# A change to a kernel

A Trainium2 kernel in Tile. Each change is traced through the code before it is run; then its result is given, and at the end why.

## The inputs

From the reference program:

~~~python
D_MODEL = 1024
BATCH = 1
SEQ = 256
DEPTH = 1
CHUNK = 64
Q_BLOCK = 128
SB_HEADS = 8
SB_HEAD_DIM = 64
SB_WIDTH = SB_HEADS * SB_HEAD_DIM
RW_HEADS = 8
RW_HEAD_DIM = 64
RW_WIDTH = RW_HEADS * RW_HEAD_DIM
W_LORA = 64
A_LORA = 64
G_LORA = 128
GN_EPS = RW_HEAD_DIM * 1e-5
N_BRANCH = 2
SB_COLS = 3 * SB_WIDTH
RW_COLS = 3 * RW_WIDTH + W_LORA + A_LORA + G_LORA
GATE_COLS = N_BRANCH * D_MODEL
IN_COLS = SB_COLS + RW_COLS + GATE_COLS
D_FF = ((8 * D_MODEL + 3 * 256 - 1) // (3 * 256)) * 256
RMS_EPS = 1e-6
MEM_LEN = 256
ATT_WIDTH = D_MODEL // 2
HEAD_DIM = 64
N_ATT_HEADS = ATT_WIDTH // HEAD_DIM
CONV_WIDTH = D_MODEL - ATT_WIDTH
CONV_K = 3
DILATED_PATTERNS = ((128, 1), (512, 4), (2048, 16))
N_MEM_HEADS = 4
MEM_HEAD_DIM = D_MODEL // N_MEM_HEADS
D_FF_2 = 4 * D_MODEL
NORM_EPS = 1e-6
NEG_INF = -1e30
IN_COLS_2 = 3 * ATT_WIDTH + 3 * CONV_WIDTH
_drawn_inputs = setup_inputs
def setup_inputs(seed=0):
    out = dict(first_inputs(seed))
    for name, value in second_inputs(seed + 1).items():
        if name != "x":
            out[name + "_2"] = value
    return out
def setup_inputs(seed=0):
    import zlib
    import numpy as np
    out = dict(_drawn_inputs(seed))
    spreads = {}
    factors = {'lnx_b': 4.558,
     'g_mix_2': 6.088,
     'g_attn_out_2': 8.0,
     'g_conv_out_2': 8.0,
     'g_xattn_2': 8.0,
     'g_mem_2': 8.0,
     'g_mlp_2': 7.439,
     'g_final_2': 2.725}
    for name, (base, spread) in spreads.items():
        noise = np.random.default_rng([zlib.crc32(name.encode()), seed]).standard_normal(out[name].shape)
        drawn = base * np.exp(spread * noise) if base else spread * noise
        out[name] = __import__('jax').numpy.asarray(drawn.astype(out[name].dtype))
    for name, factor in factors.items():
        out[name] = (out[name] * factor).astype(out[name].dtype)
    return out
~~~

## The kernel

This version passes the check below. Parts that the changes do not touch are left out, as marked.

~~~python
import math
from contextlib import ExitStack
import concourse.bass as bass
import concourse.tile as tile
from concourse import mybir
from concourse._compat import with_exitstack
F32 = mybir.dt.float32
F32R = mybir.dt.float32r
BF16 = mybir.dt.bfloat16
AF = mybir.ActivationFunctionType
ALU = mybir.AluOpType
AX = mybir.AxisListType
PSUM = bass.MemoryType.PSUM
DRAM = bass.MemoryType.DRAM
P = 128
T = 256
D = 1024
KC = D // P
# ... lines 19 to 23 left out
NH = 8
NP = NH // 2
CH = 64
# ... lines 27 to 30 left out
VECS = [
    ("norm_mix_pre", 8), ("b_gate", 16), ("mu_rw", 14), ("a0", 4), ("k_k", 4), ("k_a", 4),
    ("r_k", 4), ("lnx_w", 4), ("lnx_b", 4), ("norm_mix_post", 8), ("norm_ffn_pre", 8),
    ("norm_ffn_post", 8), ("g_mix_2", 8), ("conv_w_2", 12), ("g_attn_out_2", 4),
    ("g_conv_out_2", 4), ("g_xattn_2", 8), ("g_mem_2", 8), ("g_mlp_2", 8), ("g_final_2", 8),
]
VOFF = {}
_o = 0
for _n, _c in VECS:
    VOFF[_n] = _o
# ... lines 41 to 47 stand in the diff
COFF = {}
_o = 0
for _n, _c in CONSTS:
    COFF[_n] = (_o, _c)
    _o += _c
NCST = _o
NRES = COFF["eyeT"][0]
WEIGHTS = {
    "w_rw": (1024, 1792), "w_sb": (1024, 1536), "w_gate": (1024, 2048), "w_sb_out": (512, 1024),
    "w_rw_out": (512, 1024), "w_o": (1024, 1024), "w_ffn_gate": (1024, FF),
# ... lines 58 to 61 left out
def slabs(rows, cols):
    out, off = [], 0
    for c in range(0, cols, 256):
        for k in range(0, rows // P, KS):
            m = min(KS, rows // P - k)
            out.append((off, k, m, c))
# ... lines 68 to 71 left out
class Net:
    def __init__(self, ctx, tc, io, dbg=None):
        self.tc, self.nc, self.io = tc, tc.nc, io
# ... lines 75 to 80 left out
        self.keep = pool("keep")
# ... lines 82 to 84 left out
        self.cst = self.keep.tile([P, NRES], F32, name="cst")
        self.vec = self.keep.tile([P, NVEC], F32, name="vec")
# ... lines 87 to 94 left out
    def c(self, name):
        o, n = COFF[name]
        return self.cst[:, o:o + n]
# ... lines 98 to 102 left out
    def v(self, name, i):
        o = VOFF[name] + i
        return self.vec[:, o:o + 1]
# ... lines 106 to 144 left out
    def group(self, name, g, xh, xl, tok=False, ps=None):
        ps = self.bank() if ps is None else ps
        for b in range(blocks(name)):
            self.block(ps, name, g, b, xh, xl, tok)
        return ps
# ... lines 150 to 158 left out
        return self.pmm.tile([P, 2, T], F32, tag="mm", name="mm")
    def block(self, ps, name, g, b, xh, xl, tok):
        per = blocks(name)
        self.fetch(AHEAD)
        which, i, (hi, lo, k0, m) = self.ready.pop(0)
# ... lines 164 to 166 left out
        for c in range(2):
            cc = slice(c * P, (c + 1) * P)
# ... lines 169 to 178 left out
    def ax(self, name):
        return self.pax.tile([P, 512], F32, tag="ax", name=name)
    def sx(self, name):
        return self.psx.tile([P, 512], F32, tag="sx", name=name)
    def mm(self, out, lhsT, rhs, start=True, stop=True):
        self.nc.tensor.matmul(out, lhsT, rhs, start=start, stop=stop, skip_group_check=True)
# ... lines 185 to 187 left out
    def rstd(self, pool, src, width, tag):
        return self.rstd_sum(pool, [self.squares(pool, src)], width, tag)
# ... lines 190 to 197 left out
    def rstd_sum(self, pool, parts, width, tag, square=None):
        ps = self.ax("ssum")
        for i, p in enumerate(parts):
            self.mm(ps[:, :T], self.ones, p, start=i == 0)
        lg = pool.tile([P, T], F32, tag="t1", name="lg", bufs=1)
        r = pool.tile([P, T], F32, tag=tag, name=tag)
        self.act(lg, ps[:, :T], AF.Ln, bias=self.eps, scale=1.0 / width)
        self.act(r, lg, AF.Exp, scale=-0.5)
        if square is not None:
            self.act(square, lg, AF.Exp, scale=-1.0)
        return r
    def rstd_tok(self, pool, acc, width):
        pr = self.ax("rtok")
        for t in range(2):
            self.mm(pr[:, t:t + 1], acc[:, t * P:(t + 1) * P], self.ones[:, 0:1], start=t == 0)
        rt = pool.tile([P, 2], F32, name="rt")
        self.act(rt, pr[:, 0:2], AF.Ln, bias=self.eps, scale=1.0 / width)
        self.act(rt, rt, AF.Exp, scale=-0.5)
        return rt
    def scaled(self, src, gname, hi, lo, first=0):
        for i, s in enumerate(src, first):
            for j in range(2):
                k, g = 2 * i + j, self.v(gname, 2 * i + j)
                self.nc.scalar.activation(hi[:, k, :], s[:, j, :], AF.Copy, scale=g)
                self.nc.vector.scalar_tensor_tensor(lo[:, k, :], s[:, j, :], g, hi[:, k, :].bitcast(F32),
                                                    op0=ALU.mult, op1=ALU.subtract)
    def squares(self, pool, src):
        acc = None
        for s in src:
            acc = self.sumsq(pool, s, acc)
        return self.folded(acc)
# ... lines 229 to 231 left out
    def folded(self, acc):
        self.nc.vector.tensor_add(acc[:, 0, :], acc[:, 0, :], acc[:, 1, :])
        return acc[:, 0, :]
    def normed(self, pool, src, r, gname, hi, lo):
        for i, s in enumerate(src):
            h = pool.tile([P, 2, T], F32, tag="t2", name="nh", bufs=self.t2)
            for j in range(2):
                self.nc.vector.scalar_tensor_tensor(
                    h[:, j, :], s[:, j, :], self.v(gname, 2 * i + j), r, op0=ALU.mult, op1=ALU.mult)
            self.split(h, hi[:, 2 * i:2 * i + 2, :], lo[:, 2 * i:2 * i + 2, :])
def pair(t):
    return t.rearrange("p (o t) -> p o t", o=1).to_broadcast([P, 2, T])
def pairs(t):
    return [t[:, i:i + 2, :] for i in range(0, t.shape[1], 2)]
@with_exitstack
def network(ctx, tc, io, out, dbg=None):
    nc = tc.nc
    n = Net(ctx, tc, io, dbg)
    keep = n.keep
    eps = keep.tile([P, 4], F32, name="eps")
    nc.vector.memset(eps[:, 0:1], EPS)
    nc.vector.memset(eps[:, 1:2], 1.0)
    nc.vector.memset(eps[:, 2:3], GN_EPS)
    nc.vector.memset(eps[:, 3:4], 10.0 * math.log(2.0))
    n.ones = keep.tile([P, P], F32, name="ones")
    nc.vector.memset(n.ones, 1.0)
# ... lines 258 to 265 stand in the diff
    for g in range(2, FF // 256):
        n.plan(("w_ffn_gate", [g]), ("w_ffn_up", [g]))
    n.plan(("w_ffn_down", range(4)), ("w_kv_mem_2", range(2, 4)))
    n.plan_together(*four("w_in_2"))
    n.plan(("w_in_2", range(4, 12)))
    n.plan_together(*four("w_out_2"), then=[("w_kv_mem_2", [4])])
# ... lines 272 to 278 left out
    tmp = ctx.enter_context(tc.tile_pool(name="tmp", bufs=1, reuse_waits="tile"))
    n.psum(ctx, mm=4, ax=4)
    res = ctx.enter_context(tc.tile_pool(name="res", bufs=1, reuse_waits="tile"))
    n.x = res.tile([P, KC, T], F32, name="x")
    nc.scalar.dma_start(n.x.rearrange("p c t -> p (c t)"), io["x"])
    with ExitStack() as mid:
        mem = mid.enter_context(tc.tile_pool(name="mem", bufs=1, reuse_waits="tile"))
        kT = mem.tile([P, KC, T], F32, name="kT")
        vm = mem.tile([P, 2, D], F32, name="vm")
        kv = memory(n, mem, tmp, kT, vm)
        branch_add(n, tmp, mem, "w_o", [n.zh, n.xh], [n.zl, n.xl], "norm_mix_post", lambda: kv(0),
# ... lines 290 to 295 left out
        cross(n, tmp, kT, vm, kv)
    mlp(n, tmp, out)
def first(n):
    nc, tc = n.nc, n.tc
    with ExitStack() as ctx:
        tmp = ctx.enter_context(tc.tile_pool(name="tmp1", bufs=1))
        n.psum(ctx, mm=2, ax=3)
        sb = ExitStack()
        n.psum(sb, sx=3)
        one = ctx.enter_context(tc.tile_pool(name="one", bufs=1))
        s4 = ctx.enter_context(tc.tile_pool(name="s4", bufs=14))
        dr = ctx.enter_context(tc.tile_pool(name="dr", bufs=1, space=DRAM))
        def S(name, *shape):
            return s4.tile([P, *(shape or (NP, T))], F32, tag="s4", name=name)
        def B(name, *shape):
            return b4.tile([P, *(shape or (NP, T))], F32, tag="b4", name=name)
        xin = [S("x0"), S("x1")]
        for i in range(4):
            nc.sync.dma_start(xin[i // 2][:, 2 * (i % 2):2 * (i % 2) + 2, :].rearrange("p c t -> p (c t)"),
                              n.io["x"][:, i * 512:(i + 1) * 512])
            if i == 1:
                n.fetch(1)
        nc.scalar.dma_start(n.vec, n.io["vec"])
        n.table("natural_log_exp_and_others")
        xp = pairs(xin[0]) + pairs(xin[1])
        start = ExitStack()
        xg = start.enter_context(tc.tile_pool(name="xg", bufs=1))
        gh = xg.tile([P, KC, T], F32R, name="gh")
        gl = xg.tile([P, KC, T], F32R, name="gl")
        n.scaled(xp, "norm_mix_pre", gh, gl)
        r = n.rstd(tmp, xp, D, "rs")
        n.fetch(AHEAD)
        nc.sync.dma_start(n.cst, n.io["cst"][:, :NRES])
        lg = S("lg", 2, 512)
        lora, gup = lg[:, 0, :], lg[:, 1, :]
        nc.sync.dma_start(lora, n.io["lora"])
        nc.sync.dma_start(gup, n.io["g_up"])
        wx = S("wx", 2, 512)
        w0b = wx[:, 0, :]
        nc.sync.dma_start(w0b, n.io["w0"].rearrange("(o f) -> o f", o=1).to_broadcast([P, 512]))
        xs = wx[:, 1, :].rearrange("p (c t) -> p c t", c=2)
# ... lines 337 to 342 stand in the diff
        def shifted(g, dst, d0, scale=None):
# ... lines 344 to 350 stand in the diff
                if scale is None:
                    nc.scalar.activation(dst[:, d0 + c, :], ps[:, c, :], AF.Copy, scale=a)
                    nc.scalar.activation(t[:, c, 1:], ps[:, c, :], AF.Copy, scale=b)
                else:
                    nc.vector.scalar_tensor_tensor(dst[:, d0 + c, :], ps[:, c, :], a, scale,
                                                   op0=ALU.mult, op1=ALU.mult)
                    nc.vector.scalar_tensor_tensor(t[:, c, 1:], ps[:, c, :], b, scale,
                                                   op0=ALU.mult, op1=ALU.mult)
            nc.vector.tensor_add(dst[:, d0:d0 + 2, :], dst[:, d0:d0 + 2, :], t[:, :, 0:T])
        shifted(0, xs, 0, r)
        kf = S("k")
        shifted(1, kf, 0, r)
        n.normed(tmp, xp, r, "norm_mix_pre", n.xh, n.xl)
        shifted(2, kf, 2, r)
        start.close()
        b4 = ctx.enter_context(tc.tile_pool(name="b4", bufs=8))
        n.table("sigmoid_and_others")
        n.act(xs[0:64, 0, :], xs[0:64, 0, :], AF.Tanh)
        sg = S("sg", 2, 512)
        for h in range(2):
            ps = n.ax("wraw")
            n.mm(ps, xs[0:64, 0, h * P:(h + 1) * P], lora[0:64, :])
            wr = tmp.tile([P, 512], F32, tag="c2", name="wr", bufs=3)
            nc.vector.tensor_add(wr, ps, w0b)
            n.act(sg[:, h, :], wr, AF.Sigmoid)
        aT = S("a")
        for i in range(2):
            ps = n.ax("apre")
            for c in range(2):
                j = 2 * i + c
                n.mm(ps[:, c * T:(c + 1) * T], lora[64:128, j * P:(j + 1) * P], xs[64:128, 0, :],
                     start=c == 0)
                n.act(aT[:, j, :], ps[:, c * T:(c + 1) * T], AF.Sigmoid, bias=n.v("a0", j))
        n.act(xs[:, 1, :], xs[:, 1, :], AF.Sigmoid)
        gT = S("g")
        for i in range(2):
            ps = n.ax("gpre")
            for c in range(2):
                j = 2 * i + c
                n.mm(ps[:, c * T:(c + 1) * T], gup[:, j * P:(j + 1) * P], xs[:, 1, :], start=c == 0)
            nc.scalar.copy(gT[:, 2 * i:2 * i + 2, :], ps.rearrange("p (c t) -> p c t", c=2))
        n.table("natural_log_exp_and_others")
        lam = -math.exp(-0.5)
        EP = s4.tile([P, 4 * NP, CH + 1], F32, tag="rv", name="EP", bufs=3)
        nc.vector.memset(EP[:, :, 0:1], 1.0)
        EN = S("EN")
        for i in range(2):
            ps = n.ax("cum")
            for c in range(2):
                for h in range(2):
                    j = 2 * i + c
                    n.mm(ps[:, c * T + h * P:c * T + (h + 1) * P], sg[:, h, j * P:(j + 1) * P],
                         n.c("wmask")[:, P:], start=c == 0 and h == 0)
            n.act(EP[:, 8 * i:8 * i + 8, 1:], ps.rearrange("p (c t) -> p c t", t=CH), AF.Exp,
                  scale=lam)
            n.act(EN[:, 2 * i:2 * i + 2, :], ps.rearrange("p (c t) -> p c t", c=2), AF.Exp,
                  scale=-lam)
# ... lines 408 to 419 stand in the diff
        for i in range(2):
            ps = n.ax("kss")
            ksq = tmp.tile([P, 2, T], F32, tag="c2", name="ksq", bufs=3)
            nc.scalar.activation(ksq, kk[:, 2 * i:2 * i + 2, :], AF.Square)
            n.mm(ps, n.c("blk"), ksq)
            cl = tmp.tile([P, 2, T], F32, tag="c2", name="cl", bufs=3)
            nc.vector.tensor_scalar(cl, ps.rearrange("p (c t) -> p c t", c=2), 1e-24, None, op0=ALU.max)
            n.act(cl, cl, AF.Ln, scale=float(2 ** 20))
            n.act(cl, cl, AF.Exp, scale=-0.5, bias=n.kkb)
            nc.vector.tensor_mul(kk[:, 2 * i:2 * i + 2, :], kk[:, 2 * i:2 * i + 2, :], cl)
        AR = [S(f"AR{h}", NP, 2, P) for h in range(2)]
        for h in range(2):
# ... lines 432 to 459 stand in the diff
            for j in range(NP):
                nc.tensor.transpose(ps[:, j * P:(j + 1) * P], AR[h][:, j, 0, :], n.c("ident"))
            nc.scalar.copy(RX[h][:, :, 0, :], ps.rearrange("p (j s) -> p j s", j=NP))
        rT, vT = (s4.tile([P, NP, T], F32, tag="rv", name=k, bufs=3) for k in "rv")
        shifted(3, rT, 0)
        shifted(4, rT, 2)
        for h in range(2):
            nc.vector.tensor_mul(AR[h][:, :, 1, :].rearrange("p j (c s) -> p j c s", c=2),
                                 f5(rT, h), e5(Pin, h))
        shifted(5, vT, 0)
        shifted(6, vT, 2)
        Vt = S("Vt", 2, NP, P)
# ... lines 472 to 479 stand in the diff
            nc.vector.scalar_tensor_tensor(bon[:, j, :], rT[:, j, :], n.v("r_k", j), k2[:, j, :],
                                           op0=ALU.mult, op1=ALU.mult)
        gb = S("gb")
        for i in range(2):
            ps = n.ax("bonus")
            n.mm(ps, n.c("blk"), bon[:, 2 * i:2 * i + 2, :])
            nc.vector.tensor_mul(gb[:, 2 * i:2 * i + 2, :], ps.rearrange("p (c t) -> p c t", c=2),
                                 vT[:, 2 * i:2 * i + 2, :])
        for j in range(NP):
            nc.vector.scalar_tensor_tensor(gb[:, j, :], gb[:, j, :], n.v("lnx_b", j), gT[:, j, :],
                                           op0=ALU.add, op1=ALU.mult)
            nc.scalar.activation(gT[:, j, :], gT[:, j, :], AF.Copy, scale=n.v("lnx_w", j))
        park = dr.tile([2, P, NP * T], F32, name="park")
# ... lines 493 to 520 stand in the diff
            nc.scalar.activation(qs[:, 2 * g:2 * g + 2, :], ps, AF.Copy, scale=HD ** -0.5)
        for g in range(2):
            ps = n.group("w_sb", 2 + g, n.xh, n.xl)
            nc.scalar.copy(ks[:, 2 * g:2 * g + 2, :], ps)
# ... lines 525 to 534 stand in the diff
            nc.sync.dma_start(qf[64 * e:64 * e + 64], scrM.rearrange("h u b i t -> (h u b) (i t)"))
        nc.vector.memset(qf[:, 0:1024:33], 1.0)
        Ti = one.tile([P, 16, 32], F32, name="Ti")
        o, w = COFF["eyeT"]
        nc.scalar.dma_start(Ti.rearrange("p c t -> p (c t)"), n.io["cst"][:, o:o + w])
        for t in range(1, 32):
            pr = tmp.tile([P, 16, 32], F32, tag="c2", name="pr", bufs=3)
            q = Q[:, 0:t + 1, t:t + 1].rearrange("p i o -> p o i").to_broadcast([P, 16, t + 1])
            nc.vector.tensor_mul(pr[:, :, :t + 1], Ti[:, :, :t + 1], q)
            nc.vector.tensor_reduce(Ti[:, :, t:t + 1], pr[:, :, :t + 1], axis=AX.X, op=ALU.add)
        scrT = dr.tile([2, NH, 4, 32, 32], F32, name="scrT")
        sT = scrT.rearrange("h u b (e i) t -> e (h u b) (i t)", e=2)
# ... lines 547 to 559 stand in the diff
        sbm = one.tile([P, 384], BF16, name="sbm")
        nc.scalar.copy(sbm, sbf)
        idb = one.tile([P, P], BF16, name="idb")
        nc.scalar.copy(idb, n.c("ident"))
        sh = b4.tile([P, NP, T], F32R, tag="b4", name="sh")
        sl = b4.tile([P, NP, T], F32R, tag="b4", name="sl")
        for j in range(NP):
            po = n.sx("po")
            for r_ in range(2):
                rr = slice(64 * r_, 64 * r_ + 64)
                pz = n.sx("pz")
                n.mm(pz[:, 0:T], ks[rr, j, 0:P], qs[rr, j, :])
                n.mm(pz[:, T:T + P], ks[rr, j, P:T], qs[rr, j, P:T], start=False)
# ... lines 573 to 576 left out
                n.act(ab, ab, AF.Exp, scale=-1.0)
                n.act(ab, ab, AF.Ln, bias=n.one)
                nc.vector.scalar_tensor_tensor(zm, pz[:, :384], 0.0, ab, op0=ALU.max, op1=ALU.add)
# ... lines 580 to 583 left out
                hc = slice((2 * j + r_) * 64, (2 * j + r_) * 64 + 64)
                n.mm(po[rr, 0:T], vs_[:, 0, hc], wt[:, 0:T])
                n.mm(po[rr, P:T], vs_[:, 1, hc], wt[:, T:384], start=False)
# ... lines 587 to 590 left out
        SA = [s4.tile([P, 2, NP, P], F32, tag="rv", name=f"SA{i}", bufs=3) for i in range(3)]
        Sd = [SA[i][:, 0] for i in range(3)]
        Ac = [SA[i][:, 1] for i in range(2)]
        for i in range(3):
            nc.gpsimd.memset(SA[i][:, :2 if i < 2 else 1], 0.0)
        def solve(h):
            X = RX[h]
            for q in range(2):
                px = n.ax("px")
                for i in range(4):
                    u = 4 * q + i
                    n.mm(px[:, i * P:(i + 1) * P].rearrange("p (a s) -> p a s", a=2),
                         TT[h][:, u, :], RX[h][:, u // 2, :, 64 * (u % 2):64 * (u % 2) + 64],
                         start=i == 0)
                x0 = tmp.tile([P, 4, P], F32, tag="c2", name="x0", bufs=3)
# ... lines 606 to 612 stand in the diff
                    n.mm(px[:, i * P:(i + 1) * P], TT[h][:, 4 * q + i, :], y1[:, i, :], start=False)
                src = px.rearrange("p (j r a s) -> p j r a s", j=2, r=2, a=2)
                for i in range(2):
                    for r_ in range(2):
                        (nc.scalar.copy if r_ else nc.vector.tensor_copy)(
                            X[:, 2 * q + i, :, 64 * r_:64 * r_ + 64], src[:, i, r_])
            pg = n.ax("pg")
            py = n.ax("pgu")
# ... lines 621 to 627 stand in the diff
            nc.vector.tensor_sub(AR[h][:, :, 1, :], AR[h][:, :, 1, :],
# ... lines 629 to 636 stand in the diff
                    n.mm(pa[:, j * P:(j + 1) * P], X[cc, j, 0, :], BK[h][cc, j, 0, :], start=j == 0)
# ... lines 638 to 657 stand in the diff
            ps = n.ax("ys")
            w = len(cs) * CH
            tt = slice(cs[0] * CH, (h + 1) * P)
            for j in range(NP):
                for i, c in enumerate(cs):
                    n.mm(ps[:, j * w + i * CH:j * w + (i + 1) * CH], Sd[c - 1][:, j, :],
                         AR[h][:, j, 1, (c % 2) * CH:(c % 2 + 1) * CH], start=j == 0 and i == 0)
            nc.vector.tensor_add(Y0[:, :, tt], ps[:, :NP * w].rearrange("p (j s) -> p j s", j=NP),
                                 Y0[:, :, tt])
# ... lines 667 to 673 left out
        n.dump("Y", Y0.rearrange("p j c -> p (j c)"))
        gr = [None] * 4
        def gate(g):
# ... lines 677 to 679 left out
            ps = n.group("w_gate", g, n.xh, n.xl)
            nc.scalar.copy(gr[i][:, h:h + 2, :], ps)
        def sig(g):
            i, h = g // 2, 2 * (g % 2)
            for c in (h, h + 1):
                n.act(gr[i][:, c, :], gr[i][:, c, :], AF.Sigmoid, bias=n.v("b_gate", NP * i + c))
# ... lines 686 to 691 left out
        n.psum(ctx, mm=3)
        for g in range(4):
            ps = n.group("w_sb_out", g, sh, sl)
# ... lines 695 to 697 left out
        yc, gw, gb = S("yc"), S("gw"), S("gb")
        nc.sync.dma_start(flat(gw), park[0])
        nc.sync.dma_start(flat(gb), park[1])
        oh = s4.tile([P, NP, T], F32R, tag="rv", name="oh", bufs=3)
        ol = s4.tile([P, NP, T], F32R, tag="rv", name="ol", bufs=3)
        for i in range(2):
            ii = slice(2 * i, 2 * i + 2)
            ps = n.ax("mean")
            n.mm(ps, n.c("blk"), Y0[:, ii, :])
            yi = yc[:, ii, :]
            nc.vector.scalar_tensor_tensor(yi, ps.rearrange("p (c t) -> p c t", c=2), -1.0 / HD,
                                           Y0[:, ii, :], op0=ALU.mult, op1=ALU.add)
            sq = tmp.tile([P, 2, T], F32, tag="c2", name="ysq", bufs=3)
            nc.scalar.activation(sq, yi, AF.Square)
            pv = n.ax("var")
            n.mm(pv, n.c("blk"), sq)
            lv = tmp.tile([P, 2, T], F32, tag="c2", name="lgv", bufs=3)
            n.act(lv, pv.rearrange("p (c t) -> p c t", c=2), AF.Ln, bias=n.gneps, scale=1.0 / HD)
            n.act(lv, lv, AF.Exp, scale=-0.5)
            nc.vector.tensor_mul(yi, yi, lv)
            nc.vector.tensor_mul(yi, yi, gw[:, ii, :])
            nc.vector.tensor_add(yi, yi, gb[:, ii, :])
            n.split(yi, oh[:, ii, :], ol[:, ii, :])
        n.dump("o_rw", yc.rearrange("p j c -> p (j c)"))
        def merge(g):
            ps = n.group("w_rw_out", g, oh, ol)
            gg = slice(2 * (g % 2), 2 * (g % 2) + 2)
            t = tmp.tile([P, 2, T], F32, tag="t2", name="mt", bufs=n.t2)
            nc.vector.tensor_mul(t, ps, gr[2 + g // 2][:, gg, :])
            nc.vector.tensor_add(t, t, gr[g // 2][:, gg, :])
# ... lines 728 to 738 stand in the diff
    nc = n.nc
    f = pool.tile([P, KC, T], F32, tag="f", name="f")
    acc = None
    banks = n.together([(w, g) for g in range(4)], hi, lo) if side else None
    for g in range(4):
        ps = banks[g] if side else n.group(w, g, hi, lo)
        if g < 3:
            acc = n.sumsq(tmp, ps, acc)
        else:
            parts = [n.folded(acc)] + n.halves(tmp, ps)
        for c in range(2):
            nc.scalar.activation(f[:, 2 * g + c, :], ps[:, c, :], AF.Copy, scale=n.v(gname, 2 * g + c))
    r = pair(n.rstd_sum(tmp, parts, D, "rs"))
    filler()
    for i, (a, b) in enumerate(zip(pairs(f), pairs(n.x))):
        nc.vector.tensor_mul(a, a, r)
        nc.vector.tensor_add(b, b, a)
        n.scaled([b], after, n.xh, n.xl, i)
def plain_add(n, w, hi, lo, between=None):
    for g, ps in enumerate(n.together([(w, g) for g in range(4)], hi, lo, between)):
        n.nc.vector.tensor_add(n.x[:, 2 * g:2 * g + 2, :], ps, n.x[:, 2 * g:2 * g + 2, :])
def ffn(n, tmp, filler):
    nc, tc = n.nc, n.tc
    with tc.tile_pool(name="ffn", bufs=1, reuse_waits="tile") as pool:
        rs = []
        banks = n.together(FFN_FIRST, n.xh, n.xl, lambda: rs.append(
            pair(n.rstd_sum(tmp, [n.squares(tmp, pairs(n.x))], D, "rs"))))
        r = rs[0]
# ... lines 767 to 769 left out
        for g in range(FF // 256):
            pg = banks[2 * g] if g < 2 else n.group("w_ffn_gate", g, n.xh, n.xl)
# ... lines 772 to 774 left out
            pu = banks[2 * g + 1] if g < 2 else n.group("w_ffn_up", g, n.xh, n.xl)
# ... lines 776 to 779 left out
        n.table("natural_log_exp_and_others")
        branch_add(n, tmp, pool, "w_ffn_down", fh, fl, "norm_ffn_post", filler, "g_mix_2")
    n.dump("x2", n.x.rearrange("p j c -> p (j c)"))
def memory(n, mem, tmp, kT, vm):
    nc = n.nc
    m = mem.tile([P, KC, T], F32, tag="f", name="mraw")
# ... lines 786 to 799 stand in the diff
    with ExitStack() as ctx:
        pool = ctx.enter_context(tc.tile_pool(name="hyb", bufs=1, reuse_waits="tile"))
        r2 = pool.tile([P, T], F32, name="r2")
        rs = []
        def norms():
            acc = n.squares(tmp, pairs(n.x))
            rs.append(pair(n.rstd_sum(pool, [acc], D, "rm", r2)))
            rs.append(n.rstd_tok(pool, acc, D))
        banks = n.together([("w_in_2", g) for g in range(4)], n.xh, n.xl, norms)
        r, rt = rs
        q = pool.tile([P, NP, T], F32, name="q2")
        k = pool.tile([P, NP, T], F32, name="k2")
        v = pool.tile([P, 2, 512], F32, name="v2")
        for g in range(2):
            nc.vector.scalar_tensor_tensor(q[:, 2 * g:2 * g + 2, :], banks[g], -1.0 / math.sqrt(HD), r,
                                           op0=ALU.mult, op1=ALU.mult)
        for g in range(2):
            nc.vector.tensor_mul(k[:, 2 * g:2 * g + 2, :], banks[2 + g], r)
        for g in range(2):
            ps = n.group("w_in_2", 4 + g, n.xh, n.xl, tok=True)
            for t in range(2):
                nc.scalar.activation(v[:, t, g * 256:(g + 1) * 256], ps[:, t, :], AF.Copy,
                                     scale=rt[:, t:t + 1])
        at = pool.tile([P, NP, T], F32, name="at")
        dil = n.load_c(pool, "dil").rearrange("p (h s) -> p h s", h=2)
        for j in range(NP):
            po = n.ax("po")
            for r_ in range(2):
                rr = slice(64 * r_, 64 * r_ + 64)
                pz = n.ax("pz")
                n.mm(pz[:, 0:P], q[rr, j, 0:P], k[rr, j, 0:P])
                n.mm(pz[:, P:P + T], q[rr, j, P:T], k[rr, j, :], start=False)
# ... lines 832 to 834 left out
                for h, cols in enumerate((slice(0, P), slice(P, P + T))):
# ... lines 836 to 845 left out
                nc.tensor.transpose(pt[:, 0:P], w[:, 0:P], n.c("ident"))
                nc.tensor.transpose(pt[:, P:T], w[:, P:T], n.c("ident"))
                nc.tensor.transpose(pt[:, T:T + P], w[:, T:T + P], n.c("ident"))
# ... lines 849 to 888 left out
def cross(n, tmp, kT, vm, kv):
    nc, tc = n.nc, n.tc
    with ExitStack() as ctx:
        pool = ctx.enter_context(tc.tile_pool(name="xat", bufs=1, reuse_waits="tile"))
        n.scaled(pairs(n.x), "g_xattn_2", n.xh, n.xl)
        rs = []
        banks = n.together([("w_q_mem_2", h) for h in range(4)], n.xh, n.xl, lambda: rs.append(
            n.rstd_tok(pool, n.squares(tmp, pairs(n.x)), D)))
        rt, = rs
# ... lines 898 to 901 left out
        for h in range(4):
# ... lines 903 to 916 left out
            for t in range(2):
                n.act(w[:, t, :], pz[:, t * T:(t + 1) * T], AF.Exp, scale=rn[:, t:t + 1],
                      bias=st[:, t:t + 1],
# ... lines 920 to 941 left out
def mlp(n, tmp, out):
    nc, tc = n.nc, n.tc
    with ExitStack() as ctx:
# ... lines 945 to 956 left out
        for g in range(16):
            ps = banks[g] if g < 4 else n.group("w_up_2", g, n.xh, n.xl)
# ... lines 959 to 961 left out
            nc.vector.scalar_tensor_tensor(m, ps, 0.0, a, op0=ALU.max, op1=ALU.mult)
            n.split(m, ah[:, 2 * g:2 * g + 2, :], al[:, 2 * g:2 * g + 2, :])
        r2 = pair(r2)
        y = pool.tile([P, KC, T], F32, name="y")
        acc = None
        for g in range(4):
            gg = slice(2 * g, 2 * g + 2)
            ps = n.group("w_down_2", g, ah, al)
# ... lines 970 to 972 left out
            if g < 3:
                acc = n.sumsq(tmp, t, acc)
            else:
                parts = [n.folded(acc)] + n.halves(tmp, t)
            for c in range(2):
                nc.scalar.activation(y[:, 2 * g + c, :], t[:, c, :], AF.Copy,
                                     scale=n.v("g_final_2", 2 * g + c))
        r = pair(n.rstd_sum(tmp, parts, D, "rs"))
# ... lines 981 to 984 left out
def constants():
    import numpy as np
    i = np.arange(P)
    f = np.float32
    c = {}
    c["ident"] = np.eye(P, dtype=f)
    same = i[:, None] // 64 == i[None, :] // 64
    c["blk"] = same.astype(f)
# ... lines 993 to 998 stand in the diff
    c["sbmask"] = np.concatenate([tri, np.zeros((P, P), f), tri], 1)
    e = np.zeros((2, 16, 32), f)
    for a in range(2):
        for b in range(16):
            e[a, b, 16 * a + b] = 1
    c["eyeT"] = np.repeat(e.reshape(2, 1, 512), 64, 1).reshape(P, 512)
    c["low32"] = (same & (i[:, None] // 32 != i[None, :] // 32)).astype(f)
    c["eye64"] = np.tile(np.eye(64, dtype=f), (2, 1))
    t = np.arange(T)[:, None]
    s = np.arange(T)[None, :]
    n = ((t - s <= 128).astype(int) + ((t - s) % 4 == 0) + ((t - s) % 16 == 0)) * (s <= t)
    b = np.where(n > 0, -np.log(np.maximum(n, 1)), -NEG).astype(f)
    c["dil"] = b.reshape(2, P, T).transpose(1, 0, 2).reshape(P, 512)
    return np.ascontiguousarray(np.concatenate([c[k].reshape(P, w) for k, w in CONSTS], 1))
def arrays_of(inputs):
    import numpy as np
    g = {k: np.asarray(v) for k, v in inputs.items()}
    a = {}
    fm = lambda t: np.ascontiguousarray(t[0].T.reshape(KC, P, T).transpose(1, 0, 2).reshape(P, KC * T))
    a["x"] = fm(g["x"])
    a["mem"] = fm(g["mem_2"])
    mu = g["mu_rw"].reshape(-1)
    lo = slice(1536, 1792)
    order = lambda t: np.concatenate([t[..., lo], t[..., 512:1024], t[..., 0:512], t[..., 1024:1536]], -1)
    vecs = dict(g)
    vecs["mu_rw"] = order(mu)
    a["vec"] = np.ascontiguousarray(np.concatenate([vecs[k].reshape(c, P).T for k, c in VECS], 1))
    a["cst"] = constants()
    a["lora"] = np.ascontiguousarray(np.concatenate([g["w_up"][0], g["a_up"][0]], 0))
    a["g_up"] = np.ascontiguousarray(g["g_up"][0])
    a["w0"] = np.ascontiguousarray(g["w0"][0])
    w = g["w_in"][0]
    mats = {
        "w_sb": w[:, :1536], "w_rw": order(w[:, 1536:3328]), "w_gate": w[:, 3328:],
# ... lines 1033 to 1043 left out
def kernel(**inputs):
# ... lines 1045 to 1048 left out
    arrays, io = {}, {}
    for name, a in arrays_of(inputs).items():
        arrays[f"in_{name}"] = a
        io[name] = nc.dram_tensor(f"in_{name}", a.shape, mybir.dt.from_np(a.dtype), kind="ExternalInput").ap()
# ... lines 1053 to 1057 left out
~~~

## The check

Each version is built for the chip and then run in the instruction-level simulator with its race detector on. The run must end, and the outputs must be finite and agree with the reference within bounds. A version can fail by a data race, a semaphore race, a deadlock, NaN or inf, wrong values, a read of memory that it has not written, or a refusal by the build. The simulator fills memory that was never written with NaN and refuses most reads of bytes that still belong to an earlier tile. Tile gives a tile its slot at its first write; tiles of one tag take their slots in the order in which the code first writes them, while other ready work may be reordered; a deadlock over slots is found when the kernel is built. The race detector takes semaphore waits and drains, with what follows from them, as order. Queue order serves between TensorE's matmuls and transposes, except in the row-tile case below; on another engine it does not order a compute instruction's write after an earlier compute instruction's read, whatever the distance. It also counts as data races, when nothing orders them, two engines on one PSUM bank and 32-partition quadrant, reads included; two matmuls from different row tiles of one tiling mode into one bank and quadrant; and two Pool instructions in which different Q7 cores both read or both write the same 16 partitions, the cores being counted from each operand's start partition. A wait on an engine's compute instruction covers its earlier compute instructions. Most reads of SBUF or PSUM bytes last written under another tensor's name are refused, padding included.

## Change 1, to the kernel above

~~~diff
--- before.py
+++ after.py
@@ -41,7 +41,7 @@
     _o += _c
 NVEC = _o
 CONSTS = [
-    ("ident", 128), ("blk", 128), ("wmask", 256),
+    ("ident", 128), ("blk", 128), ("wmask", 256), ("kmask", 256),
     ("suffix", 128), ("negones", 128), ("low32", 128), ("eye64", 64),
     ("eyeT", 512), ("sbmask", 384), ("dil", 512),
 ]
@@ -258,8 +258,7 @@
     n.eps, n.one, n.gneps, n.kkb = (eps[:, i:i + 1] for i in range(4))
     four = lambda name: [(name, g) for g in range(4)]
     n.plan(("w_rw", range(7)), ("w_sb", range(6)), ("w_gate", range(6)), ("w_sb_out", range(4)),
-           ("w_rw_out", [0]), ("w_gate", [6]), ("w_rw_out", [1]),
-           ("w_gate", [7]), ("w_rw_out", [2, 3]))
+           ("w_gate", [6]), ("w_rw_out", [0]), ("w_gate", [7]), ("w_rw_out", range(1, 4)))
     n.plan_together(*four("w_o"))
     n.plan(("w_kv_mem_2", range(2)))
     n.plan_together(*FFN_FIRST)
@@ -337,6 +336,9 @@
         omu = one.tile([P, 14], F32, name="omu")
         o = VOFF["mu_rw"]
         nc.vector.tensor_scalar(omu, n.vec[:, o:o + 14], -1.0, 1.0, op0=ALU.mult, op1=ALU.add)
+        oka = one.tile([P, NP], F32, name="oka")
+        o = VOFF["k_a"]
+        nc.vector.tensor_scalar(oka, n.vec[:, o:o + NP], -1.0, 1.0, op0=ALU.mult, op1=ALU.add)
         pad = [one.tile([P, 2, T + 1], F32, name=f"pad{i}") for i in range(2)]
         for t in pad:
             nc.vector.memset(t[:, :, 0:1], 0.0)
@@ -344,7 +346,7 @@
             if scale is None:
                 ps = n.group("w_rw", g, n.xh, n.xl)
             else:
-                ps = n.group("w_rw", g, gh, gl)
+                ps = n.group("w_rw", g, gh, gl, ps=n.sx("rw").rearrange("p (c t) -> p c t", c=2))
             t = pad[g % 2]
             for c in range(2):
                 a, b = omu[:, 2 * g + c:2 * g + c + 1], n.v("mu_rw", 2 * g + c)
@@ -408,12 +410,9 @@
         c16 = lambda t: t.rearrange("p j (c s) -> p (j c) s", s=CH)
         e5 = lambda e, h: e.rearrange("p (j h c) s -> p j h c s", h=2, c=2)[:, :, h]
         f5 = lambda t, h: t.rearrange("p j (h c s) -> p j h c s", h=2, s=CH)[:, :, h]
-        Pex, Pin, Pend = EP[:, :, 0:CH], EP[:, :, 1:CH + 1], EP[:, :, CH:CH + 1]
-        DP = one.tile([P, 2, NP, CH], F32, name="DP")
-        for c in range(2):
-            pe = EP.rearrange("p (j c) s -> p j c s", c=4)[:, :, 1 + c, CH:CH + 1]
-            e64 = n.c("eye64").rearrange("p (o s) -> p o s", o=1).to_broadcast([P, NP, CH])
-            nc.vector.tensor_mul(DP[:, c, :, :], e64, pe.to_broadcast([P, NP, CH]))
+        Pex, Pin = EP[:, :, 0:CH], EP[:, :, 1:CH + 1]
+        pend = one.tile([P, NP, 4], F32, name="pend")
+        nc.vector.tensor_copy(pend.rearrange("p j (c o) -> p (j c) o", o=1), EP[:, :, CH:CH + 1])
         kk = S("kk")
         for j in range(NP):
             nc.scalar.activation(kk[:, j, :], kf[:, j, :], AF.Copy, scale=n.v("k_k", j))
@@ -432,28 +431,25 @@
             nc.vector.tensor_mul(AR[h][:, :, 0, :].rearrange("p j (c s) -> p j c s", c=2),
                                  f5(kk, h), e5(Pex, h))
         nc.vector.tensor_mul(kk, kk, aT)
-        nc.vector.tensor_mul(kk, kk, EN)
-        bt = kk
         for j in range(NP):
-            nc.vector.tensor_scalar(aT[:, j, :], aT[:, j, :], 1.0, n.v("k_a", j),
-                                    op0=ALU.subtract, op1=ALU.mult)
-        nc.vector.scalar_tensor_tensor(aT, aT, 1.0, kf, op0=ALU.add, op1=ALU.mult)
+            nc.scalar.activation(aT[:, j, :], aT[:, j, :], AF.Identity, scale=n.v("k_a", j),
+                                 bias=oka[:, j:j + 1])
+        nc.vector.tensor_mul(aT, aT, kf)
         k2 = aT
-        nc.vector.tensor_mul(EN, k2, EN)
-        kap = EN
-        be, ke = S("be"), S("ke")
-        pend = Pend.to_broadcast([P, 4 * NP, CH])
-        nc.vector.tensor_mul(c16(be), c16(bt), pend)
-        nc.vector.tensor_mul(c16(ke), c16(kap), pend)
+        KB = [S(f"KB{h}", NP, 4, CH) for h in range(2)]
+        for h in range(2):
+            nc.vector.tensor_mul(KB[h][:, :, 1:3, :], f5(kk, h), f5(EN, h))
+            for c, i in ((0, 3), (1, 0)):
+                nc.vector.tensor_mul(KB[h][:, :, i, :], f5(k2, h)[:, :, c], f5(EN, h)[:, :, c])
         RX = [S(f"R{h}", NP, 2, P) for h in range(2)]
         BK = [S(f"BK{h}", NP, 2, P) for h in range(2)]
         for h in range(2):
             for q in range(2):
                 ps = n.ax("tr")
                 for i in range(2):
-                    for k, src in enumerate((be, ke)):
+                    for k, src in enumerate((slice(1, 3), slice(0, 4, 3))):
                         nc.tensor.transpose(ps[:, (2 * i + k) * P:(2 * i + k + 1) * P],
-                                            src[:, 2 * q + i, h * P:(h + 1) * P], n.c("ident"))
+                                            KB[h][:, 2 * q + i, src, :], n.c("ident"))
                 nc.scalar.copy(BK[h][:, 2 * q:2 * q + 2, :, :],
                                ps.rearrange("p (i k s) -> p i k s", i=2, k=2))
             ps = n.ax("tr")
@@ -472,8 +468,9 @@
         for h in range(2):
             ps = n.ax("tr")
             for j in range(NP):
-                nc.tensor.transpose(ps[:, j * P:(j + 1) * P], vT[:, j, h * P:(h + 1) * P],
-                                    n.c("ident"))
+                for c in range(2):
+                    nc.tensor.transpose(ps[64 - 64 * c:128 - 64 * c, j * P:(j + 1) * P],
+                                        vT[:, j, h * P + 64 * c:h * P + 64 * c + 64], n.c("ident"))
             nc.scalar.copy(Vt[:, h, :, :], ps.rearrange("p (j s) -> p j s", j=NP))
         bon = S("bon")
         for j in range(NP):
@@ -493,28 +490,41 @@
         flat = lambda t: t.rearrange("p j c -> p (j c)")
         nc.sync.dma_start(park[0], flat(gT))
         nc.sync.dma_start(park[1], flat(gb))
-        M = [S(f"M{h}", NH, P) for h in range(2)]
-        G = [S(f"G{h}", NH, P) for h in range(2)]
+        MG = [[S(f"MG{h}{q}", NP, 2, P) for q in range(2)] for h in range(2)]
         Y0 = S("Y0")
         scrM = dr.tile([2, NH, 4, 32, 32], F32, name="scrM")
+        both = lambda c: n.c(c).rearrange("p (o x) -> p o x", o=1).to_broadcast([P, 2, 2 * P])
         for h in range(2):
-            for j in range(NP):
-                psn = n.ax("nv")
+            for q in range(2):
+                nh = []
                 for r_ in range(2):
                     rr = slice(64 * r_, 64 * r_ + 64)
-                    ar = AR[h][rr, j, :, :].rearrange("p a s -> p (a s)")
                     ps = n.ax("mgnh")
-                    n.mm(ps[:, :T], bt[rr, j, h * P:(h + 1) * P], ar)
-                    n.mm(ps[:, T:], kap[rr, j, h * P:(h + 1) * P], ar, start=False)
-                    nc.vector.tensor_mul(M[h][:, 2 * j + r_, :], ps[:, :P], n.c("wmask")[:, :P])
-                    nc.vector.tensor_mul(G[h][:, 2 * j + r_, :], ps[:, P:T], n.c("wmask")[:, P:])
-                    nh = tmp.tile([P, 2, P], F32, tag="c1", name="nhm", bufs=3)
-                    nc.vector.tensor_mul(nh.rearrange("p a s -> p (a s)"), ps[:, T:], n.c("wmask"))
-                    vs = Vt[:, h, j, rr]
-                    n.mm(psn[:, rr], nh[:, 0, :], vs, start=r_ == 0)
-                    n.mm(psn[rr, P:2 * P], vs, nh[:, 1, :], start=False)
-                nc.scalar.copy(RX[h][:, j, 1, :], psn[:, 0:P])
-                nc.scalar.copy(Y0[:, j, h * P:(h + 1) * P], psn[:, P:2 * P])
+                    for i in range(2):
+                        for c in range(2):
+                            cc = slice(64 * c, 64 * c + 64)
+                            o = ps[:, i * T:(i + 1) * T].rearrange("p (a s) -> p a s", a=2)[:, :, cc]
+                            n.mm(o, KB[h][rr, 2 * q + i, (1 - c):(4 - c):2, :],
+                                 AR[h][rr, 2 * q + i, :, cc], start=i == 0 and c == 0)
+                    ps = ps.rearrange("p (i x) -> p i x", i=2)
+                    nc.vector.tensor_mul(MG[h][q][:, r_:NP:2].rearrange("p i a s -> p i (a s)"), ps,
+                                         both("wmask"))
+                    nh.append(tmp.tile([P, 2, 2, P], F32, tag="c2", name="nhm", bufs=3))
+                    nc.vector.tensor_mul(nh[r_].rearrange("p i a s -> p i (a s)"), ps, both("kmask"))
+                for b in range(4):
+                    bb = slice(32 * b, 32 * b + 32)
+                    nc.sync.dma_start(scrM[h, 4 * q:4 * q + 4, b].rearrange("u i t -> i u t"),
+                                      MG[h][q][bb, :, 0, bb])
+                for i in range(2):
+                    j = 2 * q + i
+                    psn = n.sx("nv")
+                    for r_ in range(2):
+                        rr = slice(64 * r_, 64 * r_ + 64)
+                        vs = Vt[:, h, j, rr]
+                        n.mm(psn[:, rr], nh[r_][:, i, 0, :], vs, start=r_ == 0)
+                        n.mm(psn[rr, P:2 * P], vs, nh[r_][:, i, 1, :], start=False)
+                    nc.scalar.copy(RX[h][:, j, 1, :], psn[:, 0:P])
+                    nc.scalar.copy(Y0[:, j, h * P:(h + 1) * P], psn[:, P:2 * P])
         qs, ks, vs_ = B("qs"), B("ks"), B("vs", 2, 512)
         for g in range(2):
             ps = n.group("w_sb", g, n.xh, n.xl)
@@ -525,10 +535,6 @@
         for g in range(2):
             ps = n.group("w_sb", 4 + g, n.xh, n.xl, tok=True)
             nc.vector.tensor_copy(vs_[:, :, g * 256:(g + 1) * 256], ps)
-        for b in range(4):
-            bb = slice(32 * b, 32 * b + 32)
-            for h in range(2):
-                nc.sync.dma_start(scrM[h, :, b, :, :].rearrange("u i t -> i u t"), M[h][bb, :, bb])
         Q = S("Q", 32, 32)
         qf = Q.rearrange("p i t -> p (i t)")
         for e in range(2):
@@ -547,13 +553,14 @@
         for e in range(2):
             nc.sync.dma_start(sT[e], Ti[64 * e:64 * e + 64].rearrange("p c t -> p (c t)"))
         TT = [S(f"TT{h}", NH, P) for h in range(2)]
-        low = n.c("low32").rearrange("p (o c) -> p o c", o=1).to_broadcast([P, NH, P])
+        low = n.c("low32").rearrange("p (o c) -> p o c", o=1).to_broadcast([P, NP, P])
         for h in range(2):
             nc.gpsimd.memset(TT[h], 0.0)
             for b in range(4):
                 bb = slice(32 * b, 32 * b + 32)
                 nc.sync.dma_start(TT[h][bb, :, bb], scrT[h, :, b, :, :].rearrange("u i t -> i u t"))
-            nc.vector.tensor_mul(M[h], M[h], low)
+            for q in range(2):
+                nc.vector.tensor_mul(MG[h][q][:, :, 0, :], MG[h][q][:, :, 0, :], low)
         sbf = tmp.tile([P, 384], F32, tag="t15", name="sbf", bufs=4)
         o, w = COFF["sbmask"]
         nc.scalar.dma_start(sbf, n.io["cst"][:, o:o + w])
@@ -606,7 +613,7 @@
                 nc.scalar.copy(x0.rearrange("p i s -> p (i s)"), px)
                 py = n.ax("py")
                 for i in range(4):
-                    n.mm(py[:, i * P:(i + 1) * P], M[h][:, 4 * q + i, :], x0[:, i, :], start=i == 0)
+                    n.mm(py[:, i * P:(i + 1) * P], MG[h][q][:, i, 0, :], x0[:, i, :], start=i == 0)
                 y1 = tmp.tile([P, 4, P], F32, tag="c2", name="y1", bufs=3)
                 nc.scalar.copy(y1.rearrange("p i s -> p (i s)"), py)
                 for i in range(4):
@@ -621,7 +628,7 @@
             for j in range(NP):
                 for r_ in range(2):
                     rr = slice(64 * r_, 64 * r_ + 64)
-                    g = G[h][:, 2 * j + r_, :]
+                    g = MG[h][j // 2][:, 2 * (j % 2) + r_, 1, :]
                     n.mm(pg[rr, j * P:(j + 1) * P], X[:, j, 0, rr], g, start=j == 0)
                     n.mm(py[rr, j * P:(j + 1) * P], X[:, j, 1, rr], g, start=j == 0)
             hh = slice(h * P, (h + 1) * P)
@@ -629,8 +636,10 @@
                                  pg.rearrange("p (j s) -> p j s", j=NP))
             nc.vector.tensor_add(Y0[:, :, hh], py.rearrange("p (j s) -> p j s", j=NP), Y0[:, :, hh])
             return X
+        e64 = n.c("eye64").rearrange("p (o s) -> p o s", o=1).to_broadcast([P, NP, CH])
         def state(c, X, prev):
             h, cc = c // 2, slice(CH * (c % 2), CH * (c % 2) + CH)
+            oc = slice(CH - CH * (c % 2), P - CH * (c % 2))
             if prev is not None:
                 pa = n.ax("pa")
                 for j in range(NP):
@@ -638,20 +647,23 @@
                 for r_ in range(2):
                     rr = slice(64 * r_, 64 * r_ + 64)
                     nc.vector.tensor_sub(
-                        Ac[c - 1][rr, :, rr], DP[rr, c - 1, :, :],
+                        Ac[c - 1][rr, :, rr], e64[rr],
                         pa[rr, :].rearrange("p (j s) -> p j s", j=NP)[:, :, rr])
-            pb = n.ax("pb")
+            pb, pk = n.ax("pb"), n.ax("pk")
             for j in range(NP):
-                o = pb[:, j * P:(j + 1) * P]
-                n.mm(o, BK[h][cc, j, 1, :], Vt[cc, h, j, :], start=j == 0)
-                n.mm(o, BK[h][cc, j, 0, :], X[cc, j, 1, :], start=False)
+                jj = slice(j * P, (j + 1) * P)
+                n.mm(pk[:, jj], BK[h][oc, j, 1, :], Vt[oc, h, j, :], start=j == 0)
+                n.mm(pb[:, jj], BK[h][cc, j, 0, :], X[cc, j, 1, :], start=j == 0)
             if prev is not None:
                 for j in range(NP):
                     n.mm(pb[:, j * P:(j + 1) * P], Ac[c - 1][:, j, :], prev[:, j, :], start=False)
             for r_ in range(2):
                 rr = slice(64 * r_, 64 * r_ + 64)
-                (nc.scalar.copy if r_ else nc.vector.tensor_copy)(
-                    Sd[c][rr, :, rr], pb[rr, :].rearrange("p (j s) -> p j s", j=NP)[:, :, rr])
+                part = lambda p: p[rr, :].rearrange("p (j s) -> p j s", j=NP)[:, :, rr]
+                nc.scalar.copy(Sd[c][rr, :, rr], part(pk))
+                nc.vector.tensor_add(Sd[c][rr, :, rr], Sd[c][rr, :, rr], part(pb))
+                nc.vector.tensor_mul(Sd[c][rr, :, rr], Sd[c][rr, :, rr],
+                                     pend[rr, :, c:c + 1].to_broadcast([64, NP, CH]))
             return Sd[c]
         def outputs(h):
             cs = [c for c in (2 * h, 2 * h + 1) if c > 0]
@@ -728,11 +740,11 @@
             hi, lo = (n.zh, n.zl) if g < 2 else (n.xh, n.xl)
             n.split(t, hi[:, 2 * g:2 * g + 2, :], lo[:, 2 * g:2 * g + 2, :])
         n.table("sigmoid_and_others")
-        merge(0)
         for g in (6, 7):
             gate(g)
             sig(g)
-            merge(g - 5)
+            merge(g - 6)
+        merge(2)
         merge(3)
         n.table("natural_log_exp_and_others")
 def branch_add(n, tmp, pool, w, hi, lo, gname, filler, after, side=False):
@@ -786,14 +798,18 @@
     nc.scalar.dma_start(m.rearrange("p c t -> p (c t)"), n.io["mem"])
     mh = mem.tile([P, KC, T], F32R, name="memh")
     ml = mem.tile([P, KC, T], F32R, name="meml")
-    r = n.rstd(tmp, pairs(m), D, "rs")
-    n.normed(tmp, pairs(m), r, "g_mem_2", mh, ml)
+    n.scaled(pairs(m), "g_mem_2", mh, ml)
+    acc = n.squares(tmp, pairs(m))
+    r = pair(n.rstd_sum(mem, [acc], D, "rk"))
+    rt = n.rstd_tok(mem, acc, D)
     def kv(g, ps=None):
         ps = n.group("w_kv_mem_2", g, mh, ml, tok=g >= 4, ps=ps)
         if g < 4:
-            nc.scalar.copy(kT[:, 2 * g:2 * g + 2, :], ps)
+            nc.vector.tensor_mul(kT[:, 2 * g:2 * g + 2, :], ps, r)
         else:
-            nc.scalar.copy(vm[:, :, (g - 4) * 256:(g - 3) * 256], ps)
+            for t in range(2):
+                nc.scalar.activation(vm[:, t, (g - 4) * 256:(g - 3) * 256], ps[:, t, :], AF.Copy,
+                                     scale=rt[:, t:t + 1])
     return kv
 def hybrid(n, tmp, kv):
     nc, tc = n.nc, n.tc
@@ -993,6 +1009,7 @@
     strict = same & (i[:, None] < i[None, :])
     incl = same & (i[:, None] <= i[None, :])
     c["wmask"] = np.concatenate([np.where(strict, f(-1), f(0)), incl.astype(f)], 1)
+    c["kmask"] = np.roll(c["wmask"], 64, 0)
     c["suffix"] = np.where(i[:, None] >= i[None, :], f(-1), f(0))
     c["negones"] = np.full((P, P), -1, f)
     tri = np.where(i[:, None] < i[None, :], f(0), f(NEG))
~~~

### Trace

1. The diff, hunk by hunk.
 - CONSTS: `("kmask", 256)` goes in before `eyeT`, so NRES and `cst` grow by 256 columns.
 - Plan: `w_gate` 6 now precedes `w_rw_out` 0.
 - `oka`, [P,4], is added in `one`.
 - `shifted` with a scale takes its bank from `n.sx("rw")`.
 - DP goes; `pend` [P,4,4] comes.
 - be/ke/bt/kap become KB0 and KB1 in tag s4, with new transpose sources for BK.
 - Vt gets its two 64-row halves exchanged.
 - M and G become four MG tiles; `nhm` moves from tag c1 to c2; `nv` moves to sx; the scrM DMAs move into the loop.
 - `low`, the `solve` operands and `state` follow, with a new `pk` bank.
 - The merge order changes.
 - `memory` applies its norm after the projection.
 - `constants` gains `kmask`.

2. Constants. `np.roll(c["wmask"], 64, 0)` is [128,256], which matches the width 256. `COFF` is computed from the list, and `kmask` lies below NRES, so `nc.sync.dma_start(n.cst, n.io["cst"][:, :NRES])` writes it before use. `eyeT`, `sbmask` and `dil` are fetched through COFF. Closed.

3. Does the plan match the pops? The code runs gate(6), merge(0), gate(7), merge(1), merge(2), merge(3), and the plan is w_gate 6, w_rw_out 0, w_gate 7, w_rw_out 1..3: equal. merge(2) and merge(3) write `n.xh`, which gate(7) reads. `(n.zh, n.zl) if g < 2` keeps merge(0) and merge(1) off it, and merge(2) follows gate(7). merge(0) and merge(1) use gr[2] and gr[0], filled by gates 0, 1, 4 and 5; gr[3] is needed only from merge(2).

4. `shifted`: mm=2, ax=3, sx=3 make 8 banks, and no bank is added. The sx tile is [P,512] F32, one bank, viewed [P,2,T], the shape of an mm bank. It is read by two-op VectorE instructions with one PSUM tensor. Three uses (g=0,1,2), each released after its reads. `n.psum(sb, sx=3)` comes before. Closed.

5. Values before KB. `oka` is 1-k_a, and Identity gives a*k_a+(1-k_a), equal to (a-1)*k_a+1. The Trainium skill (ScalarE activation LUTs) lists identity among the cheap functions present in every set, so no switch is needed. `kk` is multiplied by aT only after AR has read it, and aT is rewritten after that. EP has index 4j+2h+c, so `pend[:, j, c]` with c=0..3 is the chunk end. `pend` reads EP before its rv slot passes on.

6. KB layout: slots 1,2 get b chunk 0 and b chunk 1; `((0, 3), (1, 0))` puts k chunk 0 in slot 3 and k chunk 1 in slot 0. All four are written, each [P,4,64] or [P,4,2,64] on both sides, all from partition 0.
 BK: `slice(1, 3)` gives b0,b1; `slice(0, 4, 3)` picks slots 0 and 3, which is k1,k0. So BK[..., 1, :] has rows 0-63 = chunk 1 and 64-127 = chunk 0.

7. Vt: for c=0 the output rows are 64:128, for c=1 0:64. The input is [128,64], the identity [128,128], the output [64,128]. Is this a row-tile collision in one bank? Both have K=128, so there is one row tile; only the column tile differs, which the Trainium skill (PSUM) allows. Chunk 0 sits in rows 64-127, the same order as BK's k half.

8. The `mgnh` loop by hand, h=0 q=0 r_=0. For i=0 c=0 the stationary is slots 1:4:2 = b0,k0 and the output columns are a*128+0..63; start=True. For c=1 it is 0:3:2 = k1,b1 with columns a*128+64..127; start=False. i=1 uses columns 256..511. Could the later ones add onto stale data? The first clears the whole bank in all four quadrants, a strided output sets bits only on its own columns, and no column is written twice, so each overwrites. All 512 columns are written before VectorE reads.
 Rows of chunk c: b at 64c, k at 64(1-c). `wmask` is nonzero only for row block = column block, picking b for M and G; `kmask` rolled by 64 picks k. The `nh` rows are thus exchanged as Vt's are, so the K=128 contraction pairs equal tokens.
 r_=1 runs on row tile 64 but in another `ax` tile; a reused slot waits for both mask multiplies.

9. The stationary operand is now three-dimensional, [64,2,64] with step 128, and the transposes take [P,2,64]. The Trainium skill (SBUF) describes an operand as start address plus step/count pairs with partitions from dim 0, so it is encodable. Whether the builder's shape check takes it is not printed. A three-dimensional moving operand is already used in `solve`. This remains a small build risk.

10. `psn`: r_=0 starts with psn[:,0:64] and clears the bank; psn[0:64,128:256], then psn[:,64:128] and psn[64:128,128:256] meet clear bits. K is 128 in all. Two `nh` tiles live at once with c2 bufs=3: the next q takes the third slot, then waits for matmuls written earlier. [P,2,2,P] is 2 KiB, the size of the other c2 tiles. No cycle.

11. scrM: `MG[h][q][bb, :, 0, bb]` is [32,4,32], and the target `u i t -> i u t` with u from 4q is [32,4,32]. MG's local u is 2i+r_, through `r_:NP:2`. `solve` reads u=4q+i from MG[h][q][:, i, 0]; pg reads MG[h][j//2][:, 2*(j%2)+r_, 1]. Last case j=3, r_=1: u=7, q=1, local 3; 2*1+1=3. The masking by `low` comes after the DMAs in code, and Tile holds that write.

12. s4 slots (14). At the MG loop AR2, R2, BK2, Vt, KB2 make 9, with MG4 and Y0 14, once gT and gb are freed by the park DMAs written earlier. Before: kk and EN stood in KB's place, M2 and G2 in MG's; also 14. Later Q reuses a KB slot: 12+Q+TT0=14, and TT1 follows Q's release, which does not depend on TT1. Before KB: a, g, EN, kk, k, AR2, KB2 = 9. No deadlock.

13. `state`. For c=0, `oc` is 64:128, chunk 0's k rows; for c=1, 0:64; c=2 as c=0 with h=1. pk uses row tile oc and pb row tile cc: would these collide? `pb, pk = n.ax("pb"), n.ax("pk")` are separate banks. pa, pk, pb need three ax slots, and three exist. pb's start at j=0 clears; later j columns are clear; Ac adds with start=False.
 Algebra: every term was scaled by pend along the output row; now e64 - pa, b, k are unscaled and the last multiply by `pend[rr, :, c:c+1]` applies it. Equal, the old diagonal being pend*I. Row scaling leaves relative rounding alone. ScalarE's write to Sd, then VectorE's add and multiply, are tracked by Tile; inputs start in one quadrant.

14. `memory`. `scaled` leaves out r; kT multiplies by r per token (columns), vm by rt per token (partitions). acc is the folded [P,T], used twice as in `hybrid`. rt columns t match `ps[:, t, :]`. m's last readers, squares and scaled, precede branch_add's `f` in the same tag.
 Space: `rstd_sum(mem, ...)` adds lg (1 KiB) and rk (1 KiB), plus rt; `cst` adds 1 KiB. In `first`, DP's 2 KiB goes. The totals of the later phases lie in left-out lines and cannot be formed.

15. Weighing. No fault was found. The riskiest new accesses are the row-tile matmuls of pk and pb, closed by the separate `ax` tiles, and the exchanged k halves, closed by `np.roll(c["wmask"], 64, 0)` with `oc`. What remains is a build refusal, over the three-dimensional stationary operand or about 3 KiB of later growth. The forecast is a pass.

Verdict before the run: it passes the check (chance of passing: 80 in 100).

### Result

The version was refused by the build.

~~~text
AssertionError: matmul: the stationary operand (lhsT) lowers to [[1024, 128], [192, 2], [1, 64]], which must be a [K, M] pattern with exactly one free dimension (got 3 dims including the partition dim); slice or rearrange lhsT so its free dims merge (the compiler back end: "RHS AP can only have one free dimension")
  line 1072, in kernel: network(tc, io, out)
  line 276, in network: first(n)
  line 451, in first: nc.tensor.transpose(ps[:, (2 * i + k) * P:(2 * i + k + 1) * P],
~~~

## Trying a fix

Step 9 raised this refusal as a risk. The message's [192, 2] is `slice(0, 4, 3)`, three 64-column slots apart; `(1 - c):(4 - c):2` in mgnh repeats the slip. Each stationary pair must be adjacent: order b0, k0, k1, b1 serves both, with BK indexed by chunk parity.

~~~diff
--- before.py
+++ after.py
@@ -439,7 +439,6 @@
         KB = [S(f"KB{h}", NP, 4, CH) for h in range(2)]
         for h in range(2):
-            nc.vector.tensor_mul(KB[h][:, :, 1:3, :], f5(kk, h), f5(EN, h))
-            for c, i in ((0, 3), (1, 0)):
-                nc.vector.tensor_mul(KB[h][:, :, i, :], f5(k2, h)[:, :, c], f5(EN, h)[:, :, c])
+            nc.vector.tensor_mul(KB[h][:, :, 0:4:3, :], f5(kk, h), f5(EN, h))
+            nc.vector.tensor_mul(KB[h][:, :, 1:3, :], f5(k2, h), f5(EN, h))
         RX = [S(f"R{h}", NP, 2, P) for h in range(2)]
         BK = [S(f"BK{h}", NP, 2, P) for h in range(2)]
@@ -448,7 +447,8 @@
                 ps = n.ax("tr")
                 for i in range(2):
-                    for k, src in enumerate((slice(1, 3), slice(0, 4, 3))):
+                    for k in range(2):
                         nc.tensor.transpose(ps[:, (2 * i + k) * P:(2 * i + k + 1) * P],
-                                            KB[h][:, 2 * q + i, src, :], n.c("ident"))
+                                            KB[h][:, 2 * q + i, 2 * k:2 * k + 2, :].rearrange(
+                                                "p k s -> p (k s)"), n.c("ident"))
                 nc.scalar.copy(BK[h][:, 2 * q:2 * q + 2, :, :],
                                ps.rearrange("p (i k s) -> p i k s", i=2, k=2))
@@ -505,5 +505,5 @@
                             cc = slice(64 * c, 64 * c + 64)
                             o = ps[:, i * T:(i + 1) * T].rearrange("p (a s) -> p a s", a=2)[:, :, cc]
-                            n.mm(o, KB[h][rr, 2 * q + i, (1 - c):(4 - c):2, :],
+                            n.mm(o, KB[h][rr, 2 * q + i, 2 * c:2 * c + 2, :].rearrange("p k s -> p (k s)"),
                                  AR[h][rr, 2 * q + i, :, cc], start=i == 0 and c == 0)
                     ps = ps.rearrange("p (i x) -> p i x", i=2)
@@ -644,5 +644,5 @@
                 pa = n.ax("pa")
                 for j in range(NP):
-                    n.mm(pa[:, j * P:(j + 1) * P], X[cc, j, 0, :], BK[h][cc, j, 0, :], start=j == 0)
+                    n.mm(pa[:, j * P:(j + 1) * P], X[cc, j, 0, :], BK[h][cc, j, c % 2, :], start=j == 0)
                 for r_ in range(2):
                     rr = slice(64 * r_, 64 * r_ + 64)
@@ -653,6 +653,6 @@
             for j in range(NP):
                 jj = slice(j * P, (j + 1) * P)
-                n.mm(pk[:, jj], BK[h][oc, j, 1, :], Vt[oc, h, j, :], start=j == 0)
-                n.mm(pb[:, jj], BK[h][cc, j, 0, :], X[cc, j, 1, :], start=j == 0)
+                n.mm(pk[:, jj], BK[h][oc, j, c % 2, :], Vt[oc, h, j, :], start=j == 0)
+                n.mm(pb[:, jj], BK[h][cc, j, c % 2, :], X[cc, j, 1, :], start=j == 0)
             if prev is not None:
                 for j in range(NP):
~~~

Slots 0:2 and 2:4 each merge into 128 contiguous columns. BK[..., 0, :] then holds b0 over k0 and BK[..., 1, :] k1 over b1, so `cc` selects b and `oc` selects k once the index is `c % 2`. Tile sizes, banks and instruction order of the matmuls stay. The remaining risk is a second fault hidden behind the refusal: SBUF growth in left-out pools, or the 64-column Vt transposes. A pass is likelier than not. Chance of passing: 77 in 100.

The patched version was refused by the build.

~~~text
DOES NOT COMPILE: (Matmult: I-802)Source Kernel "kernel:"File "kernel.py",line 472 [INTERNAL_ERROR] [NCC_IBIR151] PSUM partition on transpose matrix multiplication outputs must be 0, got partition 64 instead!
[cut]
~~~

### A second try, on top of the first

The first fault is gone; the back end now shows another that it hid. A transpose's PSUM output must start at partition 0, and line 472 got partition 64. The only printed transposes with an output off partition 0 are the Vt ones of the change: `64 - 64 * c` is 64 for c=0 and 0 for c=1. Step 7 cleared them as column tiles but missed this rule. The exchange itself must stay, because `nh` holds k in exchanged rows and `state` reads `Vt[oc, h, j, :]`. A whole 128-column transpose cannot exchange the halves, since its stationary operand would need two blocks in reverse order. An ordinary matmul with `ident` as moving operand gives the same rows, and `pg[rr, ...]` in `solve` already writes 64 rows at partition 64.

~~~diff
--- before.py
+++ after.py
@@ -470,6 +470,6 @@
             for j in range(NP):
                 for c in range(2):
-                    nc.tensor.transpose(ps[64 - 64 * c:128 - 64 * c, j * P:(j + 1) * P],
-                                        vT[:, j, h * P + 64 * c:h * P + 64 * c + 64], n.c("ident"))
+                    n.mm(ps[64 - 64 * c:128 - 64 * c, j * P:(j + 1) * P],
+                         vT[:, j, h * P + 64 * c:h * P + 64 * c + 64], n.c("ident"), start=j == 0)
             nc.scalar.copy(Vt[:, h, :, :], ps.rearrange("p (j s) -> p j s", j=NP))
         bon = S("bon")
~~~

Each product is the 64 token rows times the identity, [64, 128], with K=128 throughout and so one row tile. `start=j == 0` clears quadrants 2 and 3 for c=0 and 0 and 1 for c=1; later columns meet clear bits. No tile or bank is added. The build now reaches the back end, so slots and space appear settled. A small rounding of an ordinary matmul, a later verifier refusal or wrong values in `state` remain possible, but a pass is likely. Chance of passing: 84 in 100.

The patched version passed the check.

The run confirms that the refusals over stationary operands and transpose outputs are gone, and that values stay within the bounds; the patched version was not run on a chip. The two patches together cure both and add no order. The second gives up transpose mode for Vt's 16 products, while the exchanged halves stay. The `c % 2` indices in `state` passed only together with the new KB order, so no hunk is proven alone.

## Why change 1 failed

Two rules of the build decide the case, both given by the messages. Outside DoubleRow, a matmul's stationary operand, which for a transpose is the tile being transposed, must have exactly one free dimension once adjacent blocks have merged. A float32 transpose's output, as here, must start at the first PSUM partition; a float32 matmul such as `pg[rr, ...]` may write 64 rows higher up.

Before the change, both rules were kept by whole contiguous slices. `src[:, 2 * q + i, h * P:(h + 1) * P]` and `bt[rr, j, h * P:(h + 1) * P]` were single runs. Vt came from full 128-column transposes into `ps[:, j * P:(j + 1) * P]`, which span all partitions.

On a chip. The build refuses this version, so no program exists and nothing reaches a chip.

The trace in hindsight. Step 9 reached the right operand but left it as a small build risk after the false step "so it is encodable". It rested on the SBUF page's general start-and-steps description and on `solve`, where the three-dimensional pattern is the moving operand. That says nothing about the stationary side. Step 9 also lumped the transposes together, though `slice(1, 3)` merges and `slice(0, 4, 3)` does not. Step 6 listed those slots without working out their step.

Step 7 checked the shapes, the row order and the tiles of the Vt transposes, but not where their output may start, and carried the column tiles of matmuls over to transposes. Nothing printed had a transpose writing at partition 64; `pg[rr, ...]` is a matmul.

Step 15 named a build refusal, but as a residual risk beside space. The patched version passed, so space was enough. The exchanged order that steps 7, 8 and 13 rely on was sound: the patched version keeps it in Vt, `nh` and `oc`.

To carry over. When a change slices blocks out of a tile for a matmul's stationary operand or a transpose's input, work out the step and check that the free dimensions merge into one. A multi-dimensional moving operand is no evidence for the stationary one. Check too where a transpose's output starts: a matmul that writes at partition 64 is no evidence that a transpose may.
